# A change to a kernel

A Trainium2 kernel in Tile for eight cores. Each change is traced through the code before it is run; then its result is given, and at the end why.

## The inputs

From the reference program:

~~~python
D_MODEL = 1024
BATCH = 1
SEQ = 1024
DEPTH = 1
D_FF = 2816
RMS_EPS = 1e-6
SUBLN_EPS = 1e-5
CONV_WIDTH = 4
DN_HEADS = 8
DN_HEAD_DIM = 64
DN_WIDTH = DN_HEADS * DN_HEAD_DIM
DN_CHUNK = 64
DIFF_HEADS = 4
DIFF_HEAD_DIM = 64
DIFF_V_DIM = 2 * DIFF_HEAD_DIM
DIFF_QK_WIDTH = DIFF_HEADS * 2 * DIFF_HEAD_DIM
DIFF_V_WIDTH = DIFF_HEADS * DIFF_V_DIM
Q_BLOCK = 128
N_BRANCHES = 2
IN_SPLIT_SIZES = (3 * DN_WIDTH, DN_WIDTH, DN_HEADS, DN_HEADS, DIFF_QK_WIDTH, DIFF_QK_WIDTH, DIFF_V_WIDTH, N_BRANCHES * D_MODEL)
W_IN_COLS = sum(IN_SPLIT_SIZES)
kernel_name = "hybrid_gdn_diffattn_macaron"
~~~

The reference program's inputs, by name, type and shape, before any split over the cores:

~~~text
x: bfloat16 [1, 1024, 1024]
ffn1_norm: bfloat16 [1, 1024]
ffn1_w_gate: bfloat16 [1, 1024, 2816]
ffn1_w_up: bfloat16 [1, 1024, 2816]
ffn1_w_down: bfloat16 [1, 2816, 1024]
mix_norm: bfloat16 [1, 1024]
w_in: bfloat16 [1, 1024, 5648]
conv_qkv: bfloat16 [1, 4, 1536]
dn_a_log: bfloat16 [1, 8]
dn_dt_bias: bfloat16 [1, 8]
dn_out_norm: bfloat16 [1, 64]
diff_lambda_q1: bfloat16 [1, 64]
diff_lambda_k1: bfloat16 [1, 64]
diff_lambda_q2: bfloat16 [1, 64]
diff_lambda_k2: bfloat16 [1, 64]
diff_subln: bfloat16 [1, 128]
w_branch_a: bfloat16 [1, 512, 1024]
w_branch_b: bfloat16 [1, 512, 1024]
w_out: bfloat16 [1, 1024, 1024]
ffn2_norm: bfloat16 [1, 1024]
ffn2_w_gate: bfloat16 [1, 1024, 2816]
ffn2_w_up: bfloat16 [1, 1024, 2816]
ffn2_w_down: bfloat16 [1, 2816, 1024]
final_norm: bfloat16 [1024]
~~~

## The kernel

This version passes the check below.

~~~python
from contextlib import ExitStack, contextmanager
import concourse.bass as bass
from concourse import mybir
F32 = mybir.dt.float32
BF = mybir.dt.bfloat16
HF = mybir.dt.float16
HS = 2.0 ** -8
AF = mybir.ActivationFunctionType
OP = mybir.AluOpType
AX = mybir.AxisListType
P = 128
GROUPS = [list(range(8))]
EIGHT = ("core_a", "core_b", "hbm")
def input_shard_spec():
    return {
        "ffn1_w_gate": (None, None, EIGHT),
        "ffn1_w_up": (None, None, EIGHT),
        "ffn1_w_down": (None, EIGHT, None),
        "ffn2_w_gate": (None, None, EIGHT),
        "ffn2_w_up": (None, None, EIGHT),
        "ffn2_w_down": (None, EIGHT, None),
        "dn_a_log": (None, EIGHT),
        "dn_dt_bias": (None, EIGHT),
    }
def kernel(tc, ins, outs):
    nc = tc.nc
    out = outs[0]
    with ExitStack() as st:
        st.enter_context(nc.allow_low_precision(reason="fp16 activations"))
        _body(nc, tc, st, ins, out)
def _body(nc, tc, st, ins, out):
    pid = nc.partition_id()
    cst = st.enter_context(tc.sbuf_pool(name="cst", bufs=1))
    wk = st.enter_context(tc.sbuf_pool(name="wk", bufs=2))
    ps = st.enter_context(tc.psum_pool(name="ps", bufs=1))
    V, S, G, T = nc.vector, nc.scalar, nc.gpsimd, nc.tensor
    BANKS = {"f": 2, "g0": 2, "g1": 2, "t": 2}
    def pa(name="pa", dt=F32, tag="f"):
        return ps.tile([P, 512 if dt == F32 else 1024], dt, name=name, tag=tag, bufs=BANKS[tag])
    @contextmanager
    def after(*insts):
        with ExitStack() as es:
            for i in insts:
                if i is not None:
                    es.enter_context(tc.issue_after(i.ins))
            yield
    rs = [cst.tile([P, 1024], HF, name=f"rs{t}") for t in range(8)]
    hT = [cst.tile([P, 8, 8, 64], HF, name=f"hT{h}") for h in range(2)]
    ex = [cst.tile([P, 8, 192], HF, name=f"ex{h}") for h in range(2)]
    x = ins["x"]
    S.preload_act_table_set("natural_log_exp_and_others")
    x_sb = cst.tile([P, 8, 1024], BF, name="x_sb", tag="s1")
    wg1 = cst.tile([P, 8, 352], BF, name="wg1", tag="wg")
    wu1 = cst.tile([P, 8, 352], BF, name="wu1", tag="wu")
    wd1 = cst.tile([P, 3, 1024], BF, name="wd1", tag="wd")
    xo = cst.tile([P, 1024], BF, name="xo")
    g1r = cst.tile([8, P], BF, name="g1r")
    SYNC = mybir.DependencyInfo(mybir.DependencyClass.Sync, mybir.DependencyReason.DATA)
    ld_anchor = [None]
    def ld(dst, src):
        i = nc.sync.dma_start(out=dst, in_=src)
        if ld_anchor[0] is not None:
            tc.add_manual_dep(i.ins, ld_anchor[0].ins.name, SYNC, reason="bulk load out of the way of sends")
    def load_x(t):
        ld(x_sb[:, t, :], x[0, t * P:(t + 1) * P, :])
    def load_down(dst, w):
        ld(dst[:, 0:2, :], w[0, 0:256, :].rearrange("(f p) d -> p f d", p=P))
        ld(dst[0:96, 2, :], w[0, 256:352, :])
    def load_kt(dst, src):
        ld(dst, src.rearrange("(k p) c -> p k c", p=P))
    load_x(0)
    ld(g1r[:], ins["ffn1_norm"][0].rearrange("(k p) -> k p", p=P))
    for t in range(1, 4):
        load_x(t)
    load_kt(wg1[:], ins["ffn1_w_gate"][0])
    load_kt(wu1[:], ins["ffn1_w_up"][0])
    for t in range(4, 8):
        load_x(t)
    load_down(wd1, ins["ffn1_w_down"])
    ident = cst.tile([P, P], HF, name="ident")
    G.memset(ident[:], 0.0)
    G.affine_select(out=ident[:], in_=ident[:], compare_op=OP.not_equal, fill=1.0, base=0,
                    pattern=[[-1, P]], channel_multiplier=1)
    ident_b = cst.tile([P, P], BF, name="ident_b")
    G.tensor_copy(ident_b[:], ident[:])
    nhalf = cst.tile([P, 12], F32, name="nhalf")
    G.memset(nhalf[:], -0.5)
    epst = cst.tile([P, 1], F32, name="epst")
    G.memset(epst[:], 1e-6)
    one1 = cst.tile([P, 1], F32, name="one1")
    G.memset(one1[:], 1.0)
    prow_t = cst.tile([26, P], BF, name="prow_t")
    G.memset(prow_t[:], 0.0)
    xn_pool = tc.sbuf_pool(name="xnp", bufs=1)
    xnp = xn_pool.__enter__()
    xnT = [xnp.tile([P, 8, 512], HF, name=f"xnT{h}") for h in range(2)]
    ss1 = cst.tile([P, 8], F32, name="ss1")
    rs1 = cst.tile([P, 8], F32, name="rs1")
    g1T = cst.tile([P, 8], F32, name="g1T")
    pg1 = pa("pg1", BF)
    T.transpose(pg1[:, 0:8], g1r[:], ident_b[0:8, 0:8])
    V.tensor_copy(g1T[:], pg1[:, 0:8])
    rot = [0]
    def rows_rstd(t0):
        for t in (t0, t0 + 1):
            if t in (2, 3):
                jv = wk.tile([P, 1024], HF, name="jv", tag="hb", bufs=1)
                V.scalar_tensor_tensor(jv[:], x_sb[:, t, :], 1.0, x_sb[:, t, :], OP.mult, OP.mult, accum_out=ss1[:, t:t + 1])
            else:
                junk = wk.tile([P, 1024], HF, name="junk", tag="junk", bufs=1)
                S.activation(junk[:], x_sb[:, t, :], AF.Square, accum_out=ss1[:, t:t + 1])
        S.activation(ss1[:, t0:t0 + 2], ss1[:, t0:t0 + 2], AF.Ln, bias=epst[:], scale=1.0 / 1024)
        S.activation(rs1[:, t0:t0 + 2], ss1[:, t0:t0 + 2], AF.Exp, scale=-0.5)
    def x_to_T(t, tags):
        dg = wk.tile([P, P], HF, name="dg", tag="dg", bufs=3)
        V.tensor_scalar(dg[:], ident[:], rs1[:, t:t + 1], None, OP.mult)
        for h in range(2):
            pt = pa(tag=tags[rot[0] % len(tags)])
            rot[0] += 1
            for k in range(4):
                T.matmul(pt[:, k * P:(k + 1) * P], lhsT=x_sb[:, t, (4 * h + k) * P:(4 * h + k + 1) * P], rhs=dg[:],
                         start=True, stop=True)
            cols = slice((t % 4) * P, (t % 4 + 1) * P)
            if t % 2 and h and t < 4:
                for k in range(4):
                    S.activation(xnT[t // 4][:, 4 + k, cols], pt[:, k * P:(k + 1) * P], AF.Copy, scale=g1T[:, 4 + k:5 + k])
            else:
                V.tensor_tensor(xnT[t // 4][:, 4 * h:4 * h + 4, cols], pt[:].rearrange("p (k c) -> p k c", k=4),
                                g1T[:, 4 * h:4 * h + 4].unsqueeze(2).to_broadcast([P, 4, P]), OP.mult)
    rows_rstd(0)
    rows_rstd(2)
    for t in range(4):
        x_to_T(t, ["g0", "g1", "t"])
    rows_rstd(4)
    rows_rstd(6)
    ld(xo[:], x[0].rearrange("(t r i) d -> t r i d", t=8, r=8)[:, bass.ds(pid, 1), :, :].rearrange("t r i d -> t (r i) d"))
    ld(prow_t[0:8, :], ins["mix_norm"][0].rearrange("(k p) -> k p", p=P))
    ld(prow_t[8:16, :], ins["ffn2_norm"][0].rearrange("(k p) -> k p", p=P))
    conv = ins["conv_qkv"][0]
    ld(prow_t[16:20, 0:64], conv[:, bass.ds(pid * 64, 64)])
    ld(prow_t[16:20, 64:128], conv[:, bass.ds(pid * 64 + 512, 64)])
    ld(prow_t[20:24, 0:64], conv[:, bass.ds(pid * 64 + 1024, 64)])
    ld(prow_t[24:25, 0:64], ins["dn_out_norm"][:])
    ld(prow_t[24:25, 64:128], ins["dn_out_norm"][:])
    ld(prow_t[25:26, :], ins["diff_subln"][:])
    alog = cst.tile([P, 1], BF, name="alog")
    dtb = cst.tile([P, 1], BF, name="dtb")
    ld(alog[:], ins["dn_a_log"][0].partition_broadcast(P))
    ld(dtb[:], ins["dn_dt_bias"][0].partition_broadcast(P))
    lamv = cst.tile([P, 4, 64], BF, name="lamv")
    for j, nm in enumerate(["diff_lambda_q1", "diff_lambda_k1", "diff_lambda_q2", "diff_lambda_k2"]):
        ld(lamv[:, j, :], ins[nm][0].partition_broadcast(P))
    w_in = ins["w_in"][0]
    w1 = cst.tile([P, 8, 322], BF, name="w1")
    for j, off in enumerate([0, 512, 1024, 2064, 2576]):
        load_kt(w1[:, :, j * 64:(j + 1) * 64], w_in[:, bass.ds(pid * 64 + off, 64)])
    w2 = cst.tile([P, 8, 128], BF, name="w2", tag="w2")
    hp = pid // 2
    load_kt(w2[:, :, 0:128], w_in[:, bass.ds(hp * 128 + 3088, 128)])
    ab16 = cst.tile([P, 8, 16], BF, name="ab16")
    load_kt(ab16[:], w_in[:, 2048:2064])
    for j in range(2):
        V.tensor_copy(w1[:, :, 320 + j:321 + j], ab16[:, :, bass.ds(pid + 8 * j, 1)])
    gcols = [1536, 3600, 4112, 4624, 5136]
    gw = []
    ones_f = cst.tile([P, P], F32, name="ones_f")
    G.memset(ones_f[:], 1.0)
    U_f = cst.tile([P, P], F32, name="U_f")
    G.affine_select(out=U_f[:], in_=ones_f[:], compare_op=OP.is_ge, fill=0.0, base=0,
                    pattern=[[1, P]], channel_multiplier=-1)
    ident_f = cst.tile([P, P], F32, name="ident_f")
    G.tensor_copy(ident_f[:], ident[:])
    U_b = cst.tile([P, P], HF, name="U_b")
    G.tensor_copy(U_b[:], U_f[:])
    zer = wk.tile([P, P], BF, name="zer", tag="ub")
    G.memset(zer[:], 0.0)
    mqk = cst.tile([P, P], BF, name="mqk")
    G.affine_select(out=mqk[:], in_=zer[:], compare_op=OP.is_ge, fill=-1e30, base=0,
                    pattern=[[-1, P]], channel_multiplier=1)
    mkq = cst.tile([P, P], BF, name="mkq")
    G.affine_select(out=mkq[:], in_=zer[:], compare_op=OP.is_ge, fill=-1e30, base=0,
                    pattern=[[1, P]], channel_multiplier=-1)
    levels = [1, 2, 4, 8, 16, 32, 64]
    LM = cst.tile([P, 7, P], HF, name="LM")
    ub_prev = ident
    for li, b in enumerate(levels):
        nb = 2 * b
        ub = wk.tile([P, P], HF, name="ub", tag="ub")
        if nb < P:
            n = P // nb
            G.affine_select(out=ub[:].rearrange("p (a c) -> p a c", a=n), in_=U_b[:].rearrange("p (a c) -> p a c", a=n),
                            compare_op=OP.is_ge, fill=0.0, base=0, pattern=[[-nb, n], [0, nb]], channel_multiplier=1)
            G.affine_select(out=ub[:].rearrange("p (a c) -> p a c", a=n), in_=ub[:].rearrange("p (a c) -> p a c", a=n),
                            compare_op=OP.is_ge, fill=0.0, base=nb - 1, pattern=[[nb, n], [0, nb]], channel_multiplier=-1)
        else:
            G.tensor_copy(ub[:], U_b[:])
        G.tensor_tensor(LM[:, li, :], ub_prev[:], ub[:], OP.subtract)
        ub_prev = ub
    bones = cst.tile([P, P], HF, name="bones")
    G.memset(bones[:], 0.0)
    G.memset(bones[0:64, 0:64], 1.0)
    G.memset(bones[64:128, 64:128], 1.0)
    selw = cst.tile([P, 240], HF, name="selw")
    G.memset(selw[:], 0.0)
    pos = cst.tile([P, 9], F32, name="pos")
    G.iota(pos[:, 0:1], [[0, 1]], base=0, channel_multiplier=1, allow_small_or_imprecise_dtypes=True)
    G.iota(pos[:, 1:9], [[128, 8]], base=0, channel_multiplier=0, allow_small_or_imprecise_dtypes=True)
    kx = cst.tile([P, 8, 68], HF, name="kx")
    qx = cst.tile([P, 8, 68], HF, name="qx")
    G.memset(kx[:], 0.0)
    G.memset(qx[:], 0.0)
    G.memset(qx[:, :, 64:66], 1.0)
    G.memset(kx[:, :, 66:67], 1.0)
    slt = cst.tile([P, 8], F32, name="slt")
    for r in range(8):
        G.memset(slt[:, r:r + 1], 2.0 ** (-2.0 * (r // 2 + 1)))
    q_aug = [cst.tile([P, 512], HF, name=f"q_aug{h}") for h in range(2)]
    k_aug = [cst.tile([P, 512], HF, name=f"k_aug{h}") for h in range(2)]
    for h in range(2):
        G.memset(q_aug[h][64:66, :], 1.0)
    v_aug = [cst.tile([P, 4, 129], HF, name=f"v_aug{h}") for h in range(2)]
    for h in range(2):
        G.memset(v_aug[h][:, :, 128:129], 1.0)
    qkraw = cst.tile([P, 1027], HF, name="qkraw")
    vraw = cst.tile([64, 1027], HF, name="vraw")
    G.memset(qkraw[:, 0:3], 0.0)
    G.memset(vraw[:, 0:3], 0.0)
    prm = cst.tile([P, 26], F32, name="prm")
    gm32 = cst.tile([P, 16], F32, name="gm32")
    gna = cst.tile([P, 1], F32, name="gna")
    cdg = cst.tile([P, 2, 4, P], HF, name="cdg")
    nea = cst.tile([P, 1], F32, name="nea")
    nlam = cst.tile([P, 1], F32, name="nlam")
    lam_t = cst.tile([P, 2], F32, name="lam_t")
    lam_e = cst.tile([P, 3], F32, name="lam_e")
    def late_consts():
        V.tensor_reduce(selw[:, 112:128], ident[:].rearrange("p (r i) -> p i r", i=16), AX.X, OP.add)
        pprm = pa("pprm", BF)
        T.transpose(pprm[:, 0:26], prow_t[:], ident_b[0:26, 0:26])
        V.tensor_copy(prm[:], pprm[:, 0:26])
        V.tensor_scalar(gm32[:], prm[:, 0:16], 32.0, None, OP.mult)
        V.tensor_scalar(gna[:], prm[:, 24:25], 1.0 / 16, None, OP.mult)
        for tap in range(4):
            V.tensor_scalar(cdg[:, 0, tap, :], ident[:], prm[:, 16 + tap:17 + tap], None, OP.mult)
            V.tensor_scalar(cdg[0:64, 1, tap, 0:64], ident[0:64, 0:64], prm[0:64, 20 + tap:21 + tap], None, OP.mult)
        lj = wk.tile([P, 64], F32, name="lj", tag="ub")
        for j in range(2):
            V.scalar_tensor_tensor(lj[:], lamv[:, 2 * j, :], 1.0, lamv[:, 2 * j + 1, :], OP.mult, OP.mult,
                                   accum_out=lam_t[:, j:j + 1])
        slope = cst.tile([P, 1], F32, name="slope")
        V.tensor_copy(slope[:], slt[:, bass.ds(pid, 1)])
        V.tensor_scalar(kx[:, :, 64], pos[:, 0:1].to_broadcast([P, 8]), slope[:], None, OP.mult)
        V.tensor_scalar(kx[:, :, 65], pos[:, 1:9], slope[:], None, OP.mult)
        for h in range(2):
            ptk = pa("ptk", HF)
            for t in range(4):
                T.transpose(ptk[0:67, t * P:(t + 1) * P], kx[:, h * 4 + t, 0:67], ident[:])
            V.tensor_copy(k_aug[h][64:67, :], ptk[64:67, 0:512])
    def ffn_gu(f, rhs, wg, wu, hh):
        fs = 128 if f < 2 else 96
        pg, pu = pa("pg"), pa("pu")
        for k in range(8):
            T.matmul(pg[0:fs, :], lhsT=wg[:, k, f * P:f * P + fs], rhs=rhs(k), start=(k == 0), stop=(k == 7))
        for k in range(8):
            m = T.matmul(pu[0:fs, :], lhsT=wu[:, k, f * P:f * P + fs], rhs=rhs(k), start=(k == 0), stop=(k == 7))
        sg = wk.tile([P, 512], F32, name="sg", tag="sg")
        S.activation(sg[0:fs, :], pg[0:fs, :], AF.Silu)
        V.scalar_tensor_tensor(hh[0:fs, f, :], pu[0:fs, :], HS, sg[0:fs, :], OP.mult, OP.mult)
        return m
    def ffn_down(t, wd, hh, sem):
        tt = t % 4
        part = wk.tile([P, 1024], HF, name="part", tag="part", bufs=3)
        for c in range(2):
            pd = pa("pd")
            for f in range(3):
                fs = 128 if f < 2 else 96
                m = T.matmul(pd[:], lhsT=hh[0:fs, f, tt * P:(tt + 1) * P], rhs=wd[0:fs, f, c * 512:(c + 1) * 512],
                             start=(f == 0), stop=(f == 2))
            if c == 0:
                S.copy(part[:, 0:512], pd[:])
            else:
                V.tensor_copy(part[:, 512:1024], pd[:])
        inc = cc.remote_dma_broadcast_einops(rs[t][:], part[:], remote_sem=sem, rearrange="R (S i) d -> S (R i) d")
        cc.wait_inc(sem, inc, acquire=[rs[t][:]])
        return m
    def reduce_half(th, resid, xn, tag):
        r0 = th * 64
        ss = wk.tile([P, 2], F32, name="ssn", tag="ssn")
        accs = [pa("acc", tag=tag), pa("acc", tag=tag)]
        for tt in range(4):
            t = th * 4 + tt
            for c in range(2):
                T.matmul(accs[c][:], lhsT=selw[:, 112 - 16 * t:240 - 16 * t], rhs=rs[t][:, c * 512:(c + 1) * 512],
                         start=(tt == 0), stop=(tt == 3))
        r = slice(r0, r0 + 64)
        jk = wk.tile([P, 1024], HF, name="junk", tag="junk", bufs=1)
        for c in range(2):
            cs = slice(c * 512, (c + 1) * 512)
            V.scalar_tensor_tensor(xn[r, cs], accs[c][r, :], 0.5 / HS, resid[r, cs], OP.mult, OP.add)
            S.activation(jk[r, cs], xn[r, cs], AF.Square, accum_out=ss[r, c:c + 1])
        return ss
    def row_rstd(r, ss):
        rsd = wk.tile([P, 2], F32, name="rsd", tag="rsd")
        G.tensor_scalar(rsd[r, 0:1], ss[r, 0:1], ss[r, 1:2], 1024e-6, OP.add, OP.add)
        G.tensor_tensor(rsd[r, 1:2], rsd[r, 0:1], nhalf[r, 0:1], OP.pow)
        return rsd
    def norm_T(th, xn, ss, goff, dst, tag):
        r = slice(th * 64, th * 64 + 64)
        rsd = row_rstd(r, ss)
        hb = wk.tile([P, 1024], HF, name="hb", tag="hb", bufs=1)
        V.tensor_scalar(hb[r, 0:512], xn[r, 0:512], rsd[r, 1:2], None, OP.mult)
        S.activation(hb[r, 512:1024], xn[r, 512:1024], AF.Copy, scale=rsd[r, 1:2])
        for h in range(2):
            pt = pa("ptn", HF, tag=tag)
            for k in range(4):
                m = T.transpose(pt[:, k * 64:(k + 1) * 64], hb[r, (4 * h + k) * P:(4 * h + k + 1) * P], ident[r, r])
            V.tensor_tensor(dst[:, 4 * h:4 * h + 4, :], pt[:, 0:256].rearrange("p (k c) -> p k c", k=4),
                            gm32[:, goff + 4 * h:goff + 4 * h + 4].unsqueeze(2).to_broadcast([P, 4, 64]), OP.mult)
    def gather(th, src, sem):
        inc = cc.remote_dma_broadcast_einops(hT[th][:], src, remote_sem=sem, repeat="R p k i -> S p R k i")
        cc.wait_inc(sem, inc, acquire=[hT[th][:]])
    x1 = cst.tile([P, 1024], F32, name="x1")
    ho = [cst.tile([P, 8, 64], HF, name=f"ho{h}") for h in range(2)]
    hv = [hT[h][:].rearrange("p r k (t i) -> p k t r i", i=16) for h in range(2)]
    gth = cst.tile([P, 2048], HF, name="gth")
    zs = cst.tile([P, 512], HF, name="zs")
    zraw = zs
    kqT = [cst.tile([64, 4, 2, P], HF, name=f"kqT{h}") for h in range(2)]
    ods = [cst.tile([P, 192], HF, name=f"od{t}") for t in range(8)]
    H = [{}, {}]
    stt = {}
    cc = st.enter_context(tc.collective(replica_groups=GROUPS, shared_outs=[t[:] for t in rs + hT + ex], sems=36))
    sem_i = iter(cc.sems)
    def sem():
        return next(sem_i)
    hhA = wk.tile([P, 3, 512], HF, name="hh", tag="hh")
    anc = ffn_gu(0, lambda k: xnT[0][:, k, :], wg1, wu1, hhA)
    with after(anc):
        for t in range(4, 8):
            x_to_T(t, ["g0", "g1", "t"])
    for f in range(1, 3):
        ffn_gu(f, lambda k: xnT[0][:, k, :], wg1, wu1, hhA)
    for t in range(4):
        ffn_down(t, wd1, hhA, sem())
    hhB = wk.tile([P, 3, 512], HF, name="hh", tag="hh")
    anc = ffn_gu(0, lambda k: xnT[1][:, k, :], wg1, wu1, hhB)
    late_consts()
    with after(anc):
        ss = reduce_half(0, xo, x1, "g0")
    anc = ffn_gu(1, lambda k: xnT[1][:, k, :], wg1, wu1, hhB)
    with after(anc):
        norm_T(0, x1, ss, 0, ho[0][:], "g0")
    gather(0, ho[0][:], sem())
    ffn_gu(2, lambda k: xnT[1][:, k, :], wg1, wu1, hhB)
    for t in range(4, 8):
        anc = ffn_down(t, wd1, hhB, sem())
    xn_pool.__exit__(None, None, None)
    hd = st.enter_context(tc.sbuf_pool(name="hd", bufs=1))
    wg2 = cst.tile([P, 8, 352], BF, name="wg2", tag="wg")
    wu2 = cst.tile([P, 8, 352], BF, name="wu2", tag="wu")
    wd2 = cst.tile([P, 3, 1024], BF, name="wd2", tag="wd")
    wo = cst.tile([P, 8, 1024], BF, name="wo", tag="s1")
    def load_gw(c):
        w = cst.tile([P, 8, 512], BF, name=f"gw{c}", tag=f"gw{c % 2}")
        load_kt(w[:], w_in[:, gcols[c]:gcols[c] + 512])
        gw.append(w)
    def proj1(hf):
        c0 = hf * 512
        pA, pB = pa("pA"), pa("pB")
        for k in range(8):
            m = T.matmul(pA[:], lhsT=w1[:, k, 0:128], rhs=hv[hf][:, k], start=(k == 0), stop=(k == 7))
            if k == 0:
                H[hf]["pA"] = m
        for k in range(8):
            m = T.matmul(pB[:], lhsT=w1[:, k, 128:256], rhs=hv[hf][:, k], start=(k == 0), stop=(k == 7))
        S.copy(qkraw[:, 3 + c0:515 + c0], pA[:])
        V.tensor_copy(vraw[:, 3 + c0:515 + c0], pB[0:64, :])
        S.mul(q_aug[hf][0:64, :], pB[64:128, :], 0.125)
        return m
    def proj2(hf):
        pC, pD = pa("pC"), pa("pD")
        for k in range(8):
            T.matmul(pC[0:66, :], lhsT=w1[:, k, 256:322], rhs=hv[hf][:, k], start=(k == 0), stop=(k == 7))
        for k in range(8):
            m = T.matmul(pD[:], lhsT=w2[:, k, :], rhs=hv[hf][:, k], start=(k == 0), stop=(k == 7))
        H[hf]["pD"] = m
        abr = hd.tile([P, 512], F32, name="abr", tag="fa", bufs=3)
        S.copy(abr[64:66, :], pC[64:66, :])
        V.tensor_copy(k_aug[hf][0:64, :], pC[0:64, :])
        pab = pa("pab")
        for n in range(4):
            T.transpose(pab[:, 2 * n:2 * n + 2], abr[64:66, n * P:(n + 1) * P], ident_f[64:66, 64:66])
        yb_ = hd.tile([P, 2, 4], F32, name="yb_", bufs=2)
        V.tensor_copy(yb_[:], pab[:, 0:8].rearrange("p (n a) -> p a n", a=2))
        V.tensor_scalar(yb_[:, 0, :], yb_[:, 0, :], dtb[:], None, OP.add)
        ny = hd.tile([P, 2, 4], F32, name="ny", bufs=2)
        V.scalar_tensor_tensor(ny[:, 0, :], yb_[:, 0, :], -1.0, yb_[:, 0, :], OP.mult, OP.min)
        V.tensor_scalar(ny[:, 1, :], yb_[:, 1, :], -1.0, 80.0, OP.mult, OP.min)
        H[hf].update(yb=yb_, ny=ny)
        vdT = hd.tile([P, 512], HF, name="vdT", tag="mA", bufs=2)
        S.copy(vdT[:], pD[:])
        ptv = pa("ptv", HF)
        for n in range(4):
            T.transpose(ptv[:, n * P:(n + 1) * P], vdT[:, n * P:(n + 1) * P], ident[:])
        V.tensor_copy(v_aug[hf][:, :, 0:128], ptv[:, 0:512].rearrange("p (n c) -> p n c", n=4))
    def conv(hf):
        c0 = hf * 512
        pq, pv = pa("pq", tag=f"g{hf}"), pa("pv", tag=f"g{hf}")
        for tap in range(4):
            T.matmul(pq[:], lhsT=cdg[:, 0, tap, :], rhs=qkraw[:, c0 + tap:c0 + tap + 512], start=(tap == 0), stop=(tap == 3))
        for tap in range(4):
            T.matmul(pv[0:64, :], lhsT=cdg[0:64, 1, tap, 0:64], rhs=vraw[:, c0 + tap:c0 + tap + 512],
                     start=(tap == 0), stop=(tap == 3))
        qks = hd.tile([P, 512], HF, name="qks", tag="qks", bufs=1)
        vs = hd.tile([64, 512], HF, name="vs", tag="vs", bufs=1)
        a1 = S.activation(qks[:], pq[:], AF.Silu)
        a2 = S.activation(vs[:], pv[0:64, :], AF.Silu)
        with after(a1, a2):
            les = S.preload_act_table_set("natural_log_exp_and_others")
        H[hf].update(qks=qks, vs=vs, les=les)
    def gdn_pre(hf):
        with after(H[hf]["les"]):
            if hf == 0:
                S.activation(lam_e[:, 2:3], alog[:], AF.Exp)
                V.tensor_scalar(nea[:], lam_e[:, 2:3], -1.0, None, OP.mult)
            gdn_pre2(hf, H[hf]["qks"], H[hf]["vs"])
            if hf == 0:
                S.activation(lam_e[:, 0:2], lam_t[:], AF.Exp)
                V.tensor_tensor(nlam[:], lam_e[:, 1:2], lam_e[:, 0:1], OP.subtract)
                V.tensor_scalar(nlam[:], nlam[:], -0.2, None, OP.add)
    def gdn_pre2(hf, qks, vs):
        h = H[hf]
        yb_ = h["yb"]
        sqk = hd.tile([P, 512], HF, name="sqk", tag="ha", bufs=2)
        V.tensor_tensor(sqk[:], qks[:], qks[:], OP.mult)
        pn = pa("pn", tag=f"g{hf}")
        T.matmul(pn[:], lhsT=bones[:], rhs=sqk[:], start=True, stop=True)
        rq = hd.tile([P, 512], F32, name="rq", tag="fa", bufs=3)
        S.activation(rq[:], pn[:], AF.Ln, bias=epst[:])
        S.activation(rq[:], rq[:], AF.Exp, scale=-0.5)
        kq = kqT[hf]
        V.tensor_tensor(kq[:, :, 0, :], qks[64:128, :].rearrange("p (n c) -> p n c", n=4),
                        rq[64:128, :].rearrange("p (n c) -> p n c", n=4), OP.mult)
        V.scalar_tensor_tensor(kq[:, :, 1, :], qks[0:64, :].rearrange("p (n c) -> p n c", n=4), 0.125,
                               rq[0:64, :].rearrange("p (n c) -> p n c", n=4), OP.mult, OP.mult)
        ny = h["ny"]
        S.activation(ny[:], ny[:], AF.Exp)
        beta = hd.tile([P, 4], F32, name="beta", bufs=2)
        V.tensor_scalar(beta[:], ny[:, 1, :], 1.0, None, OP.add)
        S.activation(ny[:, 0, :], ny[:, 0, :], AF.Ln, bias=one1[:])
        gg = hd.tile([P, 4], F32, name="gg", bufs=2)
        V.scalar_tensor_tensor(gg[:], yb_[:, 0, :], 0.0, ny[:, 0, :], OP.max, OP.add)
        V.tensor_scalar(gg[:], gg[:], nea[:], None, OP.mult)
        V.reciprocal(beta[:], beta[:])
        pgc = pa("pgc", tag=f"g{hf}")
        T.matmul(pgc[:, 0:4], lhsT=U_f[:], rhs=gg[:], start=True, stop=True)
        T.matmul(pgc[:, 4:8], lhsT=ones_f[:], rhs=gg[:], start=True, stop=True)
        gcs = hd.tile([P, 3, 4], F32, name="gcs", bufs=2)
        V.tensor_copy(gcs[:, 0:3:2, :], pgc[:, 0:8].rearrange("p (a b) -> p a b", a=2))
        V.tensor_tensor(gcs[:, 1, :], gcs[:, 2, :], gcs[:, 0, :], OP.subtract)
        egs = hd.tile([P, 3, 4], F32, name="egs", bufs=2)
        S.activation(egs[:], gcs[:], AF.Exp)
        gU = hd.tile([P, 4, P], F32, name="gU", tag="fa", bufs=3)
        for n in range(4):
            V.tensor_scalar(gU[:, n, :], U_f[:], gg[:, n:n + 1], None, OP.mult)
        prow = pa("prow", tag=f"g{hf}")
        h["prow"] = T.matmul(prow[:], lhsT=ones_f[:], rhs=gU[:].rearrange("p n c -> p (n c)"), start=True, stop=True)
        rel = hd.tile([P, 4, P], F32, name="rel", tag="fa", bufs=3)
        for n in range(4):
            V.tensor_scalar(rel[:, n, :], prow[:, n * P:(n + 1) * P], gcs[:, 0, n:n + 1], 0.0, OP.subtract, OP.min)
        dm = hd.tile([P, 4, P], HF, name="dm", bufs=2)
        S.activation(dm[:], rel[:], AF.Exp)
        egr = hd.tile([64, 4, P], HF, name="egr", tag="ha", bufs=2)
        S.activation(egr[:].rearrange("p n c -> p (n c)"), prow[0:64, :], AF.Exp)
        V.tensor_tensor(dm[:], dm[:], U_b[:].unsqueeze(1).to_broadcast([P, 4, P]), OP.mult)
        qdec = hd.tile([64, 4, P], HF, name="qdec", bufs=2)
        V.tensor_tensor(qdec[:], kq[:, :, 1, :], egr[:], OP.mult)
        ptkv = pa("ptkv", HF, tag=f"g{hf}")
        for n in range(4):
            T.transpose(ptkv[:, n * P:n * P + 64], kq[:, n, 0, :], ident[0:64, 0:64])
            T.transpose(ptkv[:, n * P + 64:(n + 1) * P], vs[:, n * P:(n + 1) * P], ident[0:64, 0:64])
        pkv = ptkv[:, 0:512].rearrange("p (n c) -> p n c", n=4)
        rhsw = hd.tile([P, 4, P], HF, name="rhsw", bufs=2)
        r192 = hd.tile([P, 4, 192], HF, name="r192", bufs=2)
        V.tensor_tensor(rhsw[:, :, 0:64], pkv[:, :, 0:64], egs[:, 0, :].unsqueeze(2).to_broadcast([P, 4, 64]), OP.mult)
        S.copy(rhsw[:, :, 64:128], pkv[:, :, 64:128])
        V.tensor_tensor(r192[:, :, 0:64], pkv[:, :, 0:64], egs[:, 1, :].unsqueeze(2).to_broadcast([P, 4, 64]), OP.mult)
        Bm = hd.tile([P, 4, P], HF, name="Bm", bufs=2)
        for n2 in range(2):
            pk = pa("pk", tag=f"g{hf}")
            for n in range(2 * n2, 2 * n2 + 2):
                o = (n % 2) * 256
                T.matmul(pk[:, o:o + 256], lhsT=kq[:, n, 0, :], rhs=kq[:, n, :, :].rearrange("p a c -> p (a c)"),
                         start=True, stop=True)
                V.scalar_tensor_tensor(Bm[:, n, :], pk[:, o:o + 128], beta[:, n:n + 1], dm[:, n, :], OP.mult, OP.mult)
            V.tensor_tensor(r192[:, 2 * n2:2 * n2 + 2, 64:192], pk[:].rearrange("p (n c) -> p n c", n=2)[:, :, 128:256],
                            dm[:, 2 * n2:2 * n2 + 2, :], OP.mult)
        h.update(beta=beta, egs=egs, qdec=qdec, rhsw=rhsw, r192=r192, Bm=Bm)
    def gdn_levels(hf, g_anchor=None):
        h = H[hf]
        Bm = h["Bm"]
        X = hd.tile([P, 4, P], HF, name="X", bufs=3)
        Y = hd.tile([P, 4, P], HF, name="Y", bufs=3)
        identb = ident[:].unsqueeze(1).to_broadcast([P, 4, P])
        for li, b in enumerate(levels):
            BL = hd.tile([P, 4, P], HF, name="BL", tag="BL", bufs=3)
            E = V if li == 0 else G
            E.tensor_tensor(BL[:], Bm[:], LM[:, li, :].unsqueeze(1).to_broadcast([P, 4, P]), OP.mult)
            if b == 1:
                py = pa("py", tag=f"g{hf}")
                for n in range(4):
                    sl = py[:, n * P:(n + 1) * P]
                    T.matmul(sl, lhsT=BL[:, n, :], rhs=ident[:], start=True, stop=False)
                    T.matmul(sl, lhsT=ident[:], rhs=ident[:], start=False, stop=True)
                S.copy(Y[:].rearrange("p n c -> p (n c)"), py[:])
                V.tensor_tensor(X[:], identb, BL[:], OP.add)
                yield
                continue
            pq_ = pa("pq_", tag=f"g{hf}")
            for n in range(4):
                T.matmul(pq_[:, n * P:(n + 1) * P], lhsT=BL[:, n, :], rhs=Y[:, n, :], start=True, stop=True)
            Q = hd.tile([P, 4, P], HF, name="Q", bufs=2)
            S.copy(Q[:].rearrange("p n c -> p (n c)"), pq_[:])
            if b < 64:
                py = pa("py", tag=f"g{hf}")
                for n in range(4):
                    sl = py[:, n * P:(n + 1) * P]
                    T.matmul(sl, lhsT=ident[:], rhs=Y[:, n, :], start=True, stop=False)
                    T.matmul(sl, lhsT=X[:, n, :], rhs=Q[:, n, :], start=False, stop=True)
                Y2 = hd.tile([P, 4, P], HF, name="Y", bufs=3)
                V.tensor_copy(Y2[:].rearrange("p n c -> p (n c)"), py[:])
            px = pa("px", tag=f"g{hf}")
            for n in range(4):
                sl = px[:, n * P:(n + 1) * P]
                T.matmul(sl, lhsT=ident[:], rhs=X[:, n, :], start=True, stop=False)
                m = T.matmul(sl, lhsT=Q[:, n, :], rhs=X[:, n, :], start=False, stop=True)
            X2 = hd.tile([P, 4, P], HF, name="X", bufs=3)
            S.copy(X2[:].rearrange("p n c -> p (n c)"), px[:])
            X, Y = X2, Y2
            h[f"lev{li}"] = m
            h["X"] = X
            yield
    def gdn_out(hf):
        h = H[hf]
        beta, egs, qdec, rhsw, r192, X = (h[k] for k in ("beta", "egs", "qdec", "rhsw", "r192", "X"))
        pw = pa("pw", tag=f"g{hf}")
        for n in range(4):
            T.matmul(pw[:, n * P:(n + 1) * P], lhsT=X[:, n, :], rhs=rhsw[:, n, :], start=True, stop=True)
        wu = hd.tile([P, 4, P], HF, name="wu", bufs=2)
        V.tensor_tensor(wu[:], pw[:].rearrange("p (n c) -> p n c", n=4), beta[:].unsqueeze(2).to_broadcast([P, 4, P]), OP.mult)
        AnT = hd.tile([64, 4, 64], HF, name="AnT", bufs=2)
        Qe = hd.tile([64, 4, P], HF, name="Qe", bufs=2)
        Bs = hd.tile([64, 4, 64], F32, name="Bs", bufs=2)
        pb = pa("pb", tag=f"g{hf}")
        for n2 in range(2):
            p19 = pa("p19", tag=f"g{hf}")
            for n in range(2 * n2, 2 * n2 + 2):
                o = (n % 2) * 256
                T.matmul(p19[0:64, o:o + 192], lhsT=wu[:, n, 0:64], rhs=r192[:, n, :], start=True, stop=True)
                T.matmul(pb[0:64, n * 64:(n + 1) * 64], lhsT=r192[:, n, 0:64], rhs=wu[:, n, 64:128], start=True, stop=True)
                V.scalar_tensor_tensor(AnT[:, n, :], ident[0:64, 0:64], egs[0:64, 2, n:n + 1], p19[0:64, o:o + 64],
                                       OP.mult, OP.subtract)
            V.tensor_tensor(Qe[:, 2 * n2:2 * n2 + 2, :], qdec[:, 2 * n2:2 * n2 + 2, :],
                            p19[0:64, :].rearrange("p (n c) -> p n c", n=2)[:, :, 64:192], OP.subtract)
        S.copy(Bs[:].rearrange("p n c -> p (n c)"), pb[0:64, 0:256])
        for n in range(4):
            t = hf * 4 + n
            if t < 7:
                st_new = cst.tile([64, 64], HF, name=f"st{t}")
                if t == 0:
                    V.tensor_copy(st_new[:], Bs[:, n, :])
                else:
                    pS = pa("pS", tag=f"g{hf}")
                    T.matmul(pS[0:64, 0:64], lhsT=AnT[:, n, :], rhs=stt[t - 1][:], start=True, stop=True)
                    V.tensor_tensor(st_new[:], Bs[:, n, :], pS[0:64, 0:64], OP.add)
                stt[t] = st_new
            po_ = pa("po_", tag=f"g{hf}")
            T.matmul(po_[:, 0:64], lhsT=r192[:, n, 64:192], rhs=wu[:, n, 64:128], start=True, stop=(t == 0))
            if t:
                T.matmul(po_[:, 0:64], lhsT=Qe[:, n, :], rhs=stt[t - 1][:], start=False, stop=True)
            S.copy(ods[t][:, 128:192], po_[:, 0:64])
    def attn_scores(i):
        hf, n = divmod(i, 4)
        q = q_aug[hf][:, n * P:(n + 1) * P]
        mx = hd.tile([P, 2], F32, name="mx", bufs=2)
        nc_ = hf + 1
        for c in range(nc_):
            w = 512 if c < hf else (n + 1) * P
            pS = pa("psc", tag="t")
            T.matmul(pS[:, 0:w], lhsT=q[0:66, :], rhs=k_aug[c][0:66, 0:w], start=True, stop=(c < hf))
            if c == hf:
                T.matmul(pS[:, w - P:w], lhsT=ident_b[:], rhs=mqk[:], start=False, stop=True)
            if nc_ == 1:
                V.tensor_reduce(qx[:, i, 66:67], pS[:, 0:w], AX.X, OP.max, negate=True)
            else:
                V.tensor_reduce(mx[:, c:c + 1], pS[:, 0:w], AX.X, OP.max)
        if nc_ > 1:
            V.tensor_reduce(qx[:, i, 66:67], mx[:], AX.X, OP.max, negate=True)
    def attn_probs(i):
        hf, n = divmod(i, 4)
        q = q_aug[hf][:, n * P:(n + 1) * P]
        ptq = pa("ptq", HF, tag="t")
        T.transpose(ptq[0:67, 0:P], qx[:, i, 0:67], ident[:])
        V.tensor_copy(q[64:67, :], ptq[64:67, 0:P])
        pTt = hd.tile([P, 8, P], HF, name="pTt", bufs=2)
        for j0 in range(0, i + 1, 4):
            j1 = min(j0 + 4, i + 1)
            pp = pa("pp", tag="t")
            for j in range(j0, j1):
                dst = pp[:, (j - j0) * P:(j - j0 + 1) * P]
                T.matmul(dst, lhsT=k_aug[j // 4][0:67, (j % 4) * P:(j % 4 + 1) * P], rhs=q[0:67, :], start=True, stop=(j != i))
                if j == i:
                    T.matmul(dst, lhsT=ident_b[:], rhs=mkq[:], start=False, stop=True)
            S.activation(pTt[:, j0:j1, :].rearrange("p j c -> p (j c)"), pp[:, 0:(j1 - j0) * P], AF.Exp)
        return pTt
    def attn_pv(i, pTt):
        pv_ = pa("pv_", tag="t")
        for j in range(i + 1):
            T.matmul(pv_[:, 0:129], lhsT=pTt[:, j, :], rhs=v_aug[j // 4][:, j % 4, :], start=(j == 0), stop=(j == i))
        rc = hd.tile([P, 1], F32, name="rc", bufs=2)
        V.reciprocal(rc[:], pv_[:, 128:129])
        V.tensor_scalar(ods[i][:, 0:128], pv_[:, 0:128], rc[:], None, OP.mult)
    def attn_steps(hf):
        prev = None
        for i in range(hf * 4, hf * 4 + 4):
            attn_scores(i)
            yield
            pT = attn_probs(i)
            yield
            if prev:
                attn_pv(*prev)
                yield
            prev = (i, pT)
        attn_pv(*prev)
        yield
    def send_od(i):
        hf, n = divmod(i, 4)
        s = sem()
        r0 = hf * 64 + 16 * n
        inc = cc.remote_dma_broadcast_einops(ex[hf][r0:r0 + 16, :, :], ods[i][:], remote_sem=s,
                                             rearrange="R (S i) f -> S i R f")
        cc.wait_inc(s, inc, acquire=[ex[hf][r0:r0 + 16, :, :]])
    def merge(hf, tag):
        r = slice(hf * 64, hf * 64 + 64)
        e = ex[hf]
        oa = hd.tile([P, 4, P], F32, name="oa", tag="fa", bufs=3)
        for h in range(4):
            V.scalar_tensor_tensor(oa[r, h, :], e[r, 2 * h + 1, 0:128], nlam[r, :], e[r, 2 * h, 0:128], OP.mult, OP.add)
        sq = wk.tile([P, 512], F32, name="sg", tag="sg")
        sq2 = wk.tile([P, 512], F32, name="sg", tag="sg")
        ssm = hd.tile([P, 2, 12], F32, name="ssm", bufs=2)
        S.activation(sq2[r, :].rearrange("p (h c) -> p h c", h=8), e[r, :, 128:192], AF.Square)
        S.activation(sq[r, :], oa[r].rearrange("p h c -> p (h c)"), AF.Square)
        V.tensor_reduce(ssm[r, 0, 4:12], sq2[r, :].rearrange("p (h c) -> p h c", h=8), AX.X, OP.add)
        V.tensor_reduce(ssm[r, 0, 0:4], sq[r, :].rearrange("p (h c) -> p h c", h=4), AX.X, OP.add)
        V.tensor_scalar(ssm[r, 1, 0:4], ssm[r, 0, 0:4], 1.0 / 128, 1e-5, OP.mult, OP.add)
        V.tensor_scalar(ssm[r, 1, 4:12], ssm[r, 0, 4:12], 1.0 / 64, 1e-6, OP.mult, OP.add)
        S.activation(ssm[r, 1, :], ssm[r, 1, :], AF.Ln)
        S.activation(ssm[r, 1, :], ssm[r, 1, :], AF.Exp, scale=-0.5)
        rm = ssm[r, 1, :]
        om = wk.tile([P, 1024], HF, name="om", tag="part", bufs=3)
        og = hd.tile([P, 512], HF, name="og", tag="mA", bufs=2)
        G.tensor_tensor(og[r, :].rearrange("p (h c) -> p h c", h=8), e[r, :, 128:192],
                        zs[r, :].rearrange("p (h c) -> p h c", h=8), OP.mult)
        V.tensor_tensor(om[r, 0:512].rearrange("p (h c) -> p h c", h=4), oa[r], rm[:, 0:4].unsqueeze(2).to_broadcast([64, 4, P]), OP.mult)
        V.tensor_tensor(om[r, 512:1024].rearrange("p (h c) -> p h c", h=8), og[r, :].rearrange("p (h c) -> p h c", h=8),
                        rm[:, 4:12].unsqueeze(2).to_broadcast([64, 8, 64]), OP.mult)
        omT = hd.tile([P, 8, 64], HF, name="omT", tag="mA", bufs=2)
        for c in range(2):
            pto = pa("pto", HF, tag=tag)
            for k in range(4):
                T.transpose(pto[:, k * 64:(k + 1) * 64], om[r, (c * 4 + k) * P:(c * 4 + k + 1) * P], ident[r, r])
            dst = omT[:, c * 4:c * 4 + 4, :].rearrange("p k c -> p (k c)")
            if c == 0:
                V.tensor_scalar(dst, pto[:, 0:256], prm[:, 25:26], 0.8 / 16, OP.mult, OP.mult)
            else:
                S.activation(dst, pto[:, 0:256], AF.Copy, scale=gna[:])
        mg = wk.tile([P, 1024], HF, name="mg", tag="part", bufs=3)
        for c in range(2):
            cs = slice(c * 512, (c + 1) * 512)
            ya, yb = pa("ya", tag=tag), pa("yb", tag=tag)
            for k in range(4):
                T.matmul(yb[r, :], lhsT=omT[:, k, :], rhs=wab[1][:, k, cs], start=(k == 0), stop=(k == 3))
            for k in range(4):
                T.matmul(ya[r, :], lhsT=omT[:, 4 + k, :], rhs=wab[0][:, k, cs], start=(k == 0), stop=(k == 3))
            ta = wk.tile([P, 512], HF, name="ta", tag="sg")
            tb_ = wk.tile([P, 512], HF, name="tb_", tag="sg")
            V.scalar_tensor_tensor(tb_[r, :], gth[r, 1024 + c * 512:1536 + c * 512], 1.0, yb[r, :], OP.add, OP.mult)
            V.scalar_tensor_tensor(ta[r, :], gth[r, cs], 1.0, ya[r, :], OP.add, OP.mult)
            V.tensor_tensor(mg[r, cs], ta[r, :], tb_[r, :], OP.add)
        mgT = hd.tile([P, 8, 64], HF, name="mgT", tag="mA", bufs=2)
        for c in range(2):
            ptm = pa("ptm", HF, tag=tag)
            for k in range(4):
                T.transpose(ptm[:, k * 64:(k + 1) * 64], mg[r, (c * 4 + k) * P:(c * 4 + k + 1) * P], ident[r, r])
            dst = mgT[:, c * 4:c * 4 + 4, :].rearrange("p k c -> p (k c)")
            if c == 0:
                V.tensor_copy(dst, ptm[:, 0:256])
            else:
                S.copy(dst, ptm[:, 0:256])
        ss = wk.tile([P, 2], F32, name="ssn", tag="ssn")
        jk = wk.tile([P, 1024], HF, name="junk", tag="junk", bufs=1)
        for c in range(2):
            cs = slice(c * 512, (c + 1) * 512)
            pw_ = pa("pwo", tag=tag)
            for k in range(8):
                T.matmul(pw_[r, :], lhsT=mgT[:, k, :], rhs=wo[:, k, cs], start=(k == 0), stop=(k == 7))
            V.scalar_tensor_tensor(x2[r, cs], pw_[r, :], 8.0, x1[r, cs], OP.mult, OP.add)
            S.activation(jk[r, cs], x2[r, cs], AF.Square, accum_out=ss[r, c:c + 1])
        norm_T(hf, x2, ss, 8, ho[hf][:], tag)
        gather(hf, ho[hf][:], sem())
    x3 = cst.tile([P, 1024], F32, name="x3", tag="x1")
    yo = cst.tile([P, 1024], BF, name="yo", tag="xo")
    fin = [h[:].rearrange("p r k i -> p (r k i)").rearrange("p (t d) -> p t d", t=4).bitcast(BF) for h in hT]
    def final(th):
        ss = reduce_half(th, x2, x3, f"g{th}")
        r = slice(th * 64, th * 64 + 64)
        rsd = row_rstd(r, ss)
        V.scalar_tensor_tensor(yo[r, :], x3[r, :], rsd[r, 1:2], fng[r, :], OP.mult, OP.mult)
        for tt in range(4):
            t = th * 4 + tt
            s = sem()
            dst = fin[th][:, tt, :]
            inc = cc.remote_dma_broadcast_einops(dst, yo[16 * t:16 * t + 16, :], remote_sem=s, repeat="R i d -> S (R i) d")
            cc.wait_inc(s, inc, acquire=[dst])
            ld(out[0, t * P:(t + 1) * P, :], dst)
    def gates_steps():
        for c in range(5):
            if c >= 2:
                load_gw(c)
            w = gw[c]
            pt = pa("pgt")
            for th in range(2):
                for k in range(8):
                    T.matmul(pt[th * 64:(th + 1) * 64, :], lhsT=ho[th][:, k, :], rhs=w[:, k, :],
                             start=(k == 0), stop=(k == 7))
            S.copy(zraw[:] if c == 0 else gth[:, (c - 1) * 512:c * 512], pt[:])
            yield
    def weave(main, *fills):
        for _ in main:
            for f in fills:
                next(f, None)
    def drain(*gens):
        for g in gens:
            for _ in g:
                pass
    anc = proj1(0)
    conv(0)
    ld_anchor[0] = H[0]["pA"]
    load_gw(0)
    load_gw(1)
    ld_anchor[0] = None
    with after(anc):
        ss = reduce_half(1, xo, x1, "t")
    proj2(0)
    norm_T(1, x1, ss, 0, ho[1][:], "t")
    gather(1, ho[1][:], sem())
    gdn_pre(0)
    at, gt, lv, lv1 = attn_steps(0), gates_steps(), gdn_levels(0), gdn_levels(1)
    next(at)
    next(at)
    with after(H[0]["prow"]):
        proj1(1)
        conv(1)
        proj2(1)
    ld_anchor[0] = H[0]["prow"]
    for k in range(4):
        ld(wo[:, 2 * k:2 * k + 2, :], ins["w_out"][0][256 * k:256 * (k + 1), :].rearrange("(k p) c -> p k c", p=P))
    load_kt(wg2[:], ins["ffn2_w_gate"][0])
    load_kt(wu2[:], ins["ffn2_w_up"][0])
    load_down(wd2, ins["ffn2_w_down"])
    ld_anchor[0] = None
    for li in range(7):
        next(lv)
        next(at, None)
        next(at, None)
        if li == 1:
            gdn_pre(1)
        if li >= 4:
            next(lv1)
    gdn_out(0)
    drain(at)
    for i in range(4):
        send_od(i)
    drain(gt)
    wab = [cst.tile([P, 4, 1024], BF, name=f"wab{j}", tag=f"gw{1 - j}") for j in range(2)]
    load_kt(wab[0][:], ins["w_branch_a"][0])
    load_kt(wab[1][:], ins["w_branch_b"][0])
    fng = cst.tile([P, 1024], BF, name="fng", tag="w2")
    ld(fng[:], ins["final_norm"][:].partition_broadcast(P))
    V.tensor_scalar(fng[:], fng[:], 32.0, None, OP.mult)
    x2 = cst.tile([P, 1024], F32, name="x2")
    at = attn_steps(1)
    for li in range(3, 7):
        next(at, None)
        next(at, None)
        next(at, None)
        next(lv1)
    gdn_out(1)
    S.activation(zs[:], zraw[:], AF.Silu)
    les = S.activation(gth[:], gth[:], AF.Tanh, scale=0.5)
    with after(les):
        les = S.preload_act_table_set("natural_log_exp_and_others")
    with after(H[1]["lev4"], les):
        merge(0, "f")
    drain(at)
    for i in range(4, 8):
        send_od(i)
    hh = [wk.tile([P, 3, 512], HF, name="hh", tag="hh") for _ in range(2)]
    merge(1, "t")
    for f in range(3):
        ffn_gu(f, lambda k: hv[0][:, k], wg2, wu2, hh[0])
    for t in range(4):
        ffn_down(t, wd2, hh[0], sem())
    anc = ffn_gu(0, lambda k: hv[1][:, k], wg2, wu2, hh[1])
    with after(anc):
        final(0)
    for f in range(1, 3):
        ffn_gu(f, lambda k: hv[1][:, k], wg2, wu2, hh[1])
    for t in range(4, 8):
        ffn_down(t, wd2, hh[1], sem())
    final(1)
~~~

## The check

Each version is built for the chip and then run in the instruction-level simulator with its race detector on. The run must end, and the outputs must be finite and agree with the reference within bounds. A version can fail by a data race, a semaphore race, a deadlock, NaN or inf, wrong values, a read of memory that it has not written, or a refusal by the build. The simulator fills memory that was never written with NaN and refuses most reads of bytes that still belong to an earlier tile. Tile gives a tile its slot at its first write; tiles of one tag take their slots in the order in which the code first writes them, while other ready work may be reordered; a deadlock over slots is found when the kernel is built.

## Change 1, to the kernel above

~~~diff
--- before.py
+++ after.py
@@ -290,7 +290,7 @@
         for tt in range(4):
             t = th * 4 + tt
             for c in range(2):
-                T.matmul(accs[c][:], lhsT=selw[:, 112 - 16 * t:240 - 16 * t], rhs=rs[t][:, c * 512:(c + 1) * 512],
+                m = T.matmul(accs[c][:], lhsT=selw[:, 112 - 16 * t:240 - 16 * t], rhs=rs[t][:, c * 512:(c + 1) * 512],
                          start=(tt == 0), stop=(tt == 3))
         r = slice(r0, r0 + 64)
         jk = wk.tile([P, 1024], HF, name="junk", tag="junk", bufs=1)
@@ -298,6 +298,7 @@
             cs = slice(c * 512, (c + 1) * 512)
             V.scalar_tensor_tensor(xn[r, cs], accs[c][r, :], 0.5 / HS, resid[r, cs], OP.mult, OP.add)
             S.activation(jk[r, cs], xn[r, cs], AF.Square, accum_out=ss[r, c:c + 1])
+        H[th]["acc"] = m
         return ss
     def row_rstd(r, ss):
         rsd = wk.tile([P, 2], F32, name="rsd", tag="rsd")
@@ -321,6 +322,7 @@
         cc.wait_inc(sem, inc, acquire=[hT[th][:]])
     x1 = cst.tile([P, 1024], F32, name="x1")
     ho = [cst.tile([P, 8, 64], HF, name=f"ho{h}") for h in range(2)]
+    hoa = cst.tile([P, 8, P], HF, name="hoa")
     hv = [hT[h][:].rearrange("p r k (t i) -> p k t r i", i=16) for h in range(2)]
     gth = cst.tile([P, 2048], HF, name="gth")
     zs = cst.tile([P, 512], HF, name="zs")
@@ -351,6 +353,7 @@
     with after(anc):
         norm_T(0, x1, ss, 0, ho[0][:], "g0")
     gather(0, ho[0][:], sem())
+    G.tensor_copy(hoa[:, :, 0:64], ho[0][:])
     ffn_gu(2, lambda k: xnT[1][:, k, :], wg1, wu1, hhB)
     for t in range(4, 8):
         anc = ffn_down(t, wd1, hhB, sem())
@@ -525,10 +528,9 @@
                 py = pa("py", tag=f"g{hf}")
                 for n in range(4):
                     sl = py[:, n * P:(n + 1) * P]
-                    T.matmul(sl, lhsT=ident[:], rhs=Y[:, n, :], start=True, stop=False)
-                    T.matmul(sl, lhsT=X[:, n, :], rhs=Q[:, n, :], start=False, stop=True)
+                    T.matmul(sl, lhsT=X[:, n, :], rhs=Q[:, n, :], start=True, stop=True)
                 Y2 = hd.tile([P, 4, P], HF, name="Y", bufs=3)
-                V.tensor_copy(Y2[:].rearrange("p n c -> p (n c)"), py[:])
+                V.tensor_tensor(Y2[:], Y[:], py[:].rearrange("p (n c) -> p n c", n=4), OP.add)
             px = pa("px", tag=f"g{hf}")
             for n in range(4):
                 sl = px[:, n * P:(n + 1) * P]
@@ -730,10 +732,8 @@
                 load_gw(c)
             w = gw[c]
             pt = pa("pgt")
-            for th in range(2):
-                for k in range(8):
-                    T.matmul(pt[th * 64:(th + 1) * 64, :], lhsT=ho[th][:, k, :], rhs=w[:, k, :],
-                             start=(k == 0), stop=(k == 7))
+            for k in range(8):
+                T.matmul(pt[:], lhsT=hoa[:, k, :], rhs=w[:, k, :], start=(k == 0), stop=(k == 7))
             S.copy(zraw[:] if c == 0 else gth[:, (c - 1) * 512:c * 512], pt[:])
             yield
     def weave(main, *fills):
@@ -752,17 +752,13 @@
     ld_anchor[0] = None
     with after(anc):
         ss = reduce_half(1, xo, x1, "t")
-    proj2(0)
+    with after(H[1]["acc"]):
+        proj2(0)
     norm_T(1, x1, ss, 0, ho[1][:], "t")
     gather(1, ho[1][:], sem())
+    G.tensor_copy(hoa[:, :, 64:128], ho[1][:])
     gdn_pre(0)
     at, gt, lv, lv1 = attn_steps(0), gates_steps(), gdn_levels(0), gdn_levels(1)
-    next(at)
-    next(at)
-    with after(H[0]["prow"]):
-        proj1(1)
-        conv(1)
-        proj2(1)
     ld_anchor[0] = H[0]["prow"]
     for k in range(4):
         ld(wo[:, 2 * k:2 * k + 2, :], ins["w_out"][0][256 * k:256 * (k + 1), :].rearrange("(k p) c -> p k c", p=P))
@@ -770,16 +766,37 @@
     load_kt(wu2[:], ins["ffn2_w_up"][0])
     load_down(wd2, ins["ffn2_w_down"])
     ld_anchor[0] = None
-    for li in range(7):
-        next(lv)
-        next(at, None)
-        next(at, None)
-        if li == 1:
-            gdn_pre(1)
-        if li >= 4:
-            next(lv1)
+    def step(g, n=1):
+        for _ in range(n):
+            next(g, None)
+    step(at, 2)
+    step(lv)
+    step(at, 2)
+    step(lv)
+    with after(H[0]["prow"]):
+        proj1(1)
+        conv(1)
+    step(lv)
+    step(at, 2)
+    step(gt)
+    with after(H[0]["prow"]):
+        proj2(1)
+    gdn_pre(1)
+    step(lv)
+    step(at, 2)
+    step(gt)
+    step(lv)
+    step(lv1)
+    step(at, 2)
+    step(gt)
+    step(lv)
+    step(lv1)
+    step(at, 2)
+    step(gt)
+    step(lv)
+    step(lv1)
+    drain(at)
     gdn_out(0)
-    drain(at)
     for i in range(4):
         send_od(i)
     drain(gt)
@@ -791,18 +808,22 @@
     V.tensor_scalar(fng[:], fng[:], 32.0, None, OP.mult)
     x2 = cst.tile([P, 1024], F32, name="x2")
     at = attn_steps(1)
-    for li in range(3, 7):
-        next(at, None)
-        next(at, None)
-        next(at, None)
-        next(lv1)
-    gdn_out(1)
+    step(at, 2)
+    step(lv1)
     S.activation(zs[:], zraw[:], AF.Silu)
     les = S.activation(gth[:], gth[:], AF.Tanh, scale=0.5)
     with after(les):
         les = S.preload_act_table_set("natural_log_exp_and_others")
+    step(at, 2)
+    step(lv1)
+    step(at, 2)
+    step(lv1)
     with after(H[1]["lev4"], les):
         merge(0, "f")
+    step(at, 2)
+    step(lv1)
+    step(at, 2)
+    gdn_out(1)
     drain(at)
     for i in range(4, 8):
         send_od(i)
~~~

### Trace

1. Hunks in order.
 - `reduce_half`: the last matmul is kept in `m` and stored as `H[th]["acc"]`.
 - New tile `hoa` [P, 8, 128] HF in `cst`, bufs 1, its own name.
 - `G.tensor_copy(hoa[:, :, 0:64], ho[0][:])` after `gather(0)`.
 - `gdn_levels`: the identity matmul into `py` goes; VectorE adds `Y` and `py` into `Y2`.
 - `gates_steps`: 8 matmuls with `hoa` replace 16 with `ho[th]`; PSUM tag "f".
 - `proj2(0)` is put behind `H[1]["acc"]`; the second `hoa` half is copied after `gather(1)`.
 - `proj1(1)`, `conv(1)`, `proj2(1)`, `gdn_pre(1)`, gates and attention steps are re-woven.
 - `zs`/`gth` activations and `merge(0)` move ahead of the last `lv1` step and `gdn_out(1)`.

2. `H[th]["acc"]`: is `H` bound at the call? `H = [{}, {}]` runs before the first `reduce_half(0, xo, x1, "g0")`. `H[1]["acc"]` is set in `reduce_half(1, ...)` just above its use. The edge binds TensorE instructions of `proj2(0)` behind a matmul that needs `rs[4..7]`, whose sends precede it in code. `proj2(0)` writes tag "f" and the reduction tag "t", so no slot is held across the wait.

3. Level arithmetic. Before: `ident^T Y + X^T Q`; after: `Y + X^T Q`. `py` gets `start=True, stop=True` on four disjoint 128-column slices, each complete in one matmul, so a later clear of the bank's bits loses nothing. The add has one PSUM input and one SBUF input, which agrees with the Trainium skill's PSUM page (a VectorE instruction may take at most one tensor from PSUM). Shapes are [P, 4, P] throughout. The output is fp16 in SBUF. Values hold.

4. Could the new read of `Y` exhaust its 3 slots? At `lv` level 5, live tiles are Y4, the first Y of `lv1`, and Y5: three. Y4 is freed by the add that writes Y5. Level 1 of `lv1` then takes that slot. Level 6 (b = 64) makes no Y. For X: X4, X'0, X5; X'1 takes X4's; X6 takes X'0's; X'2 takes X5's. The order `lv`, `lv1`, `lv`, `lv1`, `lv`, `lv1` is the old order. No cycle.

5. Step counts. `step(lv)` appears 7 times, for 7 levels. `lv1` gets 3 steps before `at = attn_steps(1)`, then levels 3, 4, 5, then `merge(0)`, then level 6: seven. `H[1]["lev4"]` exists when `merge(0)` reads it. For `at` of half 0: 12 yields, s0 p0 s1 p1 pv0 s2 p2 pv1 s3 p3 pv2 pv3, and six `step(at, 2)` cover them. `pTt` has 2 slots, and pv0 precedes p2.

6. Is anything of half 1 read before it exists? Half 0 attention touches `k_aug[0]`, `v_aug[0]`, `q_aug[0]` only. `gdn_pre(1)` follows `conv(1)` and `proj2(1)`, which supply `qks`, `vs`, `les`, `yb`, `ny`. `qks` and `vs` have one slot each, and `gdn_pre(0)`, the reader of the old tile, is earlier in code. That closes it.

7. Gates. `hoa[:, k, :]` is 128 stationary columns: 0:64 from `ho[0]`, 64:128 from `ho[1]`, the row order of the old `pt[th * 64:...]`. Both copies are SBUF to SBUF on GpSimd, legal, and precede the first `step(gt)`. Later `norm_T(hf, x2, ...)` rewrites `ho` but not `hoa`, and Tile tracks those reads. `load_gw(2)` waits for the gate 0 matmuls on tag `gw0`; those need `gw[0]` and `hoa`, neither behind it. Gate 4 is drained before `wab` and before `Silu` of `zraw`.

8. `merge(0)` moved earlier: its `ex[0]` data come from `send_od(0..3)`, already in code on every core; `x2`, `wab`, `fng` are made before it. Its PSUM tag "f" has no unfinished holder. `oa` takes an "fa" slot, whose prior tiles are all read in `gdn_pre`. The second `gather(0)` still follows all cores' `send_od`, hence their reads of `hT[0]`. The send order and semaphore order are unchanged.

9. Space: `hoa` adds 8 * 128 * 2 = 2048 bytes per partition and nothing is freed. Does it fit? The Trainium skill's SBUF page gives about 208 KiB usable, 212,992 bytes. The sum pads each tile to 32 bytes.
 - `cst`, inputs: rs 16384, hT 16384, ex 6144, s1 16384, wg 5632, wu 5632, wd 6144, xo 2048, g1r 256: 75008.
 - ident and ident_b 512, nhalf 64, epst/one1 64, prow_t 256, ss1/rs1/g1T 96, alog/dtb 64, lamv 512, w1 5152, w2 2048, ab16 256: 84032.
 - ones_f/U_f/ident_f 1536, U_b 256, masks 512, LM 1792, bones 256, selw 480, pos 64, kx/qx 2176, slt 32: 91136.
 - q_aug/k_aug 4096, v_aug 2112, qkraw/vraw 4160, prm 128, gm32 64, gna 32, cdg 2048, four small 128, slope 32: 103936.
 - x1 4096, ho 2048, gth 4096, zs 1024, kqT 4096, ods 3072, gw0/gw1 16384, st0..6 896, x2 4096: 143744 without `hoa`.
 - `wk`: hb 2048, junk 2048, dg 768, ub 512, sg 4096, part 6144, hh 6144, ssn/rsd 128: 21888.

10. `hd`, which replaces the smaller `xnp` (16384): fa 6144, mA 2048, qks 1024, vs 1024, ha 2048, dm 2048, qdec 2048, rhsw 2048, r192 3072, Bm 2048, X 3072, Y 3072, BL 3072, Q 2048, wu 2048, AnT 1024, Qe 2048, Bs 2048, pTt 4096, which is 46080; the small ones (yb_, ny, beta, gg, gcs, egs, mx, rc, ssm) 832. Total 46912.
 - Before: 143744 + 21888 + 46912 = 212544, under 212992 by 448 bytes.
 - After: 214592, over by 1600.

 The tags `xo`, `x1`, `w2`, `s1`, `gw` are already shared in that sum, and no hunk drops a tile. `xnp` has closed before `hd` opens, so it offers no more room. The passing total agrees with a 208 KiB limit, with under one `hoa` to spare.

11. Weighing. Arithmetic, slots, step counts, sends and PSUM rules close. The one open fault is space, met when the build allocates and independent of any schedule. The limit is given only as "about" 208 KiB, so some doubt stays. If the space is there, the riskiest access is the gate matmul on `hoa`, closed by the two `G.tensor_copy` lines. The forecast is that the build refuses the kernel because SBUF overflows by about 1.6 KB per partition.

Verdict before the run: the build refuses it (chance of passing: 33 in 100).

### Result

The version was refused by the build.

~~~text
ValueError: Not enough space for pool "hd" with 45.8125 kb per partition, max_allocated=0 in MemoryType.SB. There was 44.125 kb per partition left
Pool allocated at kernel.py:409
~~~

## Trying a fix

Steps 9 and 10 found it: "hd" needs 45.8125 kb (46,912 bytes), 44.125 kb (45,184) is left, 1,728 short; `hoa` added 2,048. At least 1,728 bytes must return. `x2` is first written after the last gate matmul on `hoa`, so both can share one slot.

~~~diff
--- before.py
+++ after.py
@@ -323,5 +323,5 @@
     x1 = cst.tile([P, 1024], F32, name="x1")
     ho = [cst.tile([P, 8, 64], HF, name=f"ho{h}") for h in range(2)]
-    hoa = cst.tile([P, 8, P], HF, name="hoa")
+    hoa = cst.tile([P, 8, P], HF, name="hoa", tag="x2")
     hv = [hT[h][:].rearrange("p r k (t i) -> p k t r i", i=16) for h in range(2)]
     gth = cst.tile([P, 2048], HF, name="gth")
@@ -807,5 +807,5 @@
     ld(fng[:], ins["final_norm"][:].partition_broadcast(P))
     V.tensor_scalar(fng[:], fng[:], 32.0, None, OP.mult)
-    x2 = cst.tile([P, 1024], F32, name="x2")
+    x2 = cst.tile([P, 1024], F32, name="x2", tag="x2")
     at = attn_steps(1)
     step(at, 2)
~~~

The shared slot is 4,096 bytes, so the 2,048 of `hoa` return and "hd" fits with 320 to spare. The new wait holds the first write of `x2` in `merge(0)` behind gates that `drain(gt)` has already issued; `wab` needs those gates finished too, so no cycle arises. The remaining risk is a fault in the re-woven steps that the refusal hid. Chance of passing: 83 in 100.

The patched version passed the check.

The run confirms that the patched version fits and passes the check; it was not run on a chip, and the 320 spare bytes are a sum, not a printed figure. The patch cures the fault and keeps the whole change. No overlap is given up: `merge(0)` reads `wab` before it writes `x2`, and `wab` already waits for the gates. One shared slot for "junk" and "hb", untried, would also free 2,048 bytes.

## Why change 1 failed

Tiles of one tag share slots as large as the largest tile, and a tile whose tag no other tile shares keeps its bytes in `cst` from the start, however late it is used. The pool opened last, after `xn_pool.__exit__`, therefore meets the shortage. Before the change no `hoa` stood in `cst`, and only a margin smaller than that tile protected these lines.

On a chip. The build refuses this version, so no program exists and nothing reaches a chip.

The trace in hindsight. The forecast was right, and for the right cause: steps 9 and 10 decided it, and the total of 46912 for `hd` is exact.

Step 10 is false in "under 212992 by 448 bytes": by the message the margin was 320. It is also false in "over by 1600", which step 11 repeats as "about 1.6 KB". The listed `cst` and `wk` tiles recount to 167,680 with `hoa`; adding the 45,184 left gives 212,864, so 128 bytes below 212,992 are not accounted for by printed tiles.

The result settles step 11's doubt whether the space is there, though the message does not print the limit itself. Step 8 is false in that the prior "fa" tiles are all read in `gdn_pre`: `abr` has that tag too, and `proj2` reads it, which is also earlier in the code, so the conclusion stands. The patched version ran the reordered weave and the VectorE add of `Y` and `py`, which agrees with steps 3, 4 and 5.

To carry over. When a change adds a persistent tile to a kernel whose pools nearly fill SBUF, add up every tag's slots in bytes over the pools that are open together, at the point where that sum is largest (here where the last pool opens), including tiles used only later. Check whether the new tile can share a tag with one whose life does not overlap.
